# Both gate projections recast as a seven-product (Winograd) 2x2 block multiply, with the weight prefetcher, SBUF pools and host weight layout reworked to carry it

A Trainium2 kernel in Tile, reviewed for correctness before it was run.

## The reference

~~~python
import jax, jax.numpy as jnp
from jax import lax
import numpy as np
D_MODEL = 1024
BATCH = 1
SEQ = 512
DEPTH = 1
CHUNK = 128
RET_HEADS = 4
RET_DK = 128
RET_DV = 256
RET_QK_W = RET_HEADS * RET_DK
RET_V_W = RET_HEADS * RET_DV
SGU_GROUPS = 4
SGU_W = 1024
SGU_GW = SGU_W // SGU_GROUPS
D_FF = 2816
CONV_W = 3
ROPE_BASE = 10000.0
EPS = 1e-6
IN_SPLITS = (RET_QK_W, RET_QK_W, RET_V_W, RET_V_W, SGU_W, SGU_W, D_MODEL, D_MODEL)
IN_W = sum(IN_SPLITS)
kernel_name = "hybrid_retention_sgu_convffn_block"
def _rmsnorm(x, g):
    xf = x.astype(jnp.float32)
    y = xf * lax.rsqrt(jnp.mean(xf * xf, axis=-1, keepdims=True) + EPS)
    return (y * g.astype(jnp.float32)).astype(x.dtype)
def _layernorm(x, g=None, b=None):
    xf = x.astype(jnp.float32)
    mu = jnp.mean(xf, axis=-1, keepdims=True)
    var = jnp.mean(jnp.square(xf - mu), axis=-1, keepdims=True)
    y = (xf - mu) * lax.rsqrt(var + EPS)
    if g is not None:
        y = y * g.astype(jnp.float32) + b.astype(jnp.float32)
    return y.astype(x.dtype)
def _rotary(t):
    S, d = t.shape[1], t.shape[-1]
    half = d // 2
    inv_freq = 1.0 / (ROPE_BASE ** (jnp.arange(half, dtype=jnp.float32) / half))
    ang = jnp.arange(S, dtype=jnp.float32)[:, None] * inv_freq[None, :]
    cos = jnp.cos(ang)[None, :, None, :].astype(t.dtype)
    sin = jnp.sin(ang)[None, :, None, :].astype(t.dtype)
    t1, t2 = t[..., :half], t[..., half:]
    return jnp.concatenate([t1 * cos - t2 * sin, t1 * sin + t2 * cos], axis=-1)
def _to_chunks(t):
    B, S, H, d = t.shape
    return t.reshape(B, S // CHUNK, CHUNK, H, d).transpose(0, 3, 1, 2, 4)
def _from_chunks(t):
    B, H, N, C, d = t.shape
    return t.transpose(0, 2, 3, 1, 4).reshape(B, N * C, H, d)
def _retention_one_direction(q, k, v, log_gamma, strict):
    dt = q.dtype
    idx = jnp.arange(CHUNK, dtype=jnp.float32)
    diff = idx[:, None] - idx[None, :]
    mask = (diff > 0) if strict else (diff >= 0)
    lg = log_gamma[:, None, None]
    dmat = jnp.where(mask[None], jnp.exp(jnp.where(mask, diff, 0.0)[None] * lg), 0.0)
    s = jnp.einsum('bhncd,bhnmd->bhncm', q, k) * dmat[None, :, None].astype(dt)
    intra = jnp.einsum('bhncm,bhnme->bhnce', s, v)
    zeta = jnp.exp((CHUNK - 1.0 - idx)[None, :] * log_gamma[:, None]).astype(dt)
    xi = jnp.exp((idx + 1.0)[None, :] * log_gamma[:, None]).astype(dt)
    decay_c = jnp.exp(CHUNK * log_gamma).astype(dt)[None, :, None, None]
    kv = jnp.einsum('bhnmd,bhnme->nbhde', k, v * zeta[None, :, None, :, None])
    def step(state, kv_n):
        return decay_c * state + kv_n, state
    _, r_prev = lax.scan(step, jnp.zeros_like(kv[0]), kv)
    cross = jnp.einsum('bhncd,nbhde->bhnce', q * xi[None, :, None, :, None], r_prev)
    return intra + cross
def _retention_branch(q, k, v, g, ret_decay_logit, w_ret_o):
    B, S, _ = q.shape
    q = _rotary(q.reshape(B, S, RET_HEADS, RET_DK))
    k = _rotary(k.reshape(B, S, RET_HEADS, RET_DK)) * (RET_DK ** -0.5)
    v = v.reshape(B, S, RET_HEADS, RET_DV)
    log_gamma = jax.nn.log_sigmoid(ret_decay_logit.astype(jnp.float32))
    fwd = _retention_one_direction(_to_chunks(q), _to_chunks(k), _to_chunks(v), log_gamma[0], False)
    qb, kb, vb = (jnp.flip(t, axis=1) for t in (q, k, v))
    bwd = _retention_one_direction(_to_chunks(qb), _to_chunks(kb), _to_chunks(vb), log_gamma[1], True)
    o = _from_chunks(fwd) + jnp.flip(_from_chunks(bwd), axis=1)
    o = _layernorm(o).reshape(B, S, RET_V_W)
    return (o * jax.nn.silu(g)) @ w_ret_o
def _sgu_branch(u, sv, sgu_ln_g, sgu_ln_b, w_spatial, b_spatial, w_sgu_o):
    B, S, _ = u.shape
    u = jax.nn.gelu(u)
    sv = _layernorm(jax.nn.gelu(sv), sgu_ln_g, sgu_ln_b)
    svc = sv.reshape(B, S // CHUNK, CHUNK, SGU_GROUPS, SGU_GW)
    mixed = jnp.einsum('gpq,bnqgc->bnpgc', w_spatial, svc) + b_spatial.T[None, None, :, :, None]
    y = u * mixed.reshape(B, S, SGU_W)
    return y @ w_sgu_o
def _conv_gated_mlp(h, w_up, conv_w, conv_b, w_down):
    hid = h @ w_up
    c = hid.shape[-1]
    hid = lax.conv_general_dilated(
        hid, conv_w.reshape(CONV_W, 1, c), window_strides=(1,),
        padding=((CONV_W // 2, CONV_W // 2),),
        dimension_numbers=('NWC', 'WIO', 'NWC'), feature_group_count=c) + conv_b
    a, b = jnp.split(hid, 2, axis=-1)
    return (jax.nn.gelu(a) * b) @ w_down
def setup_inputs(seed: int = 0) -> dict:
    key = jax.random.key(seed)
    ks = jax.random.split(key, 20)
    f32 = jnp.float32
    nrm = lambda k, shape, s: jax.random.normal(k, shape, f32) * s
    gamma0 = 1.0 - 2.0 ** (-5.0 - np.arange(RET_HEADS, dtype=np.float32))
    logit0 = jnp.asarray(np.log(gamma0) - np.log1p(-gamma0), f32)
    return {
        "x": nrm(ks[0], (BATCH, SEQ, D_MODEL), 1.0),
        "g_pre_mix": 1.0 + nrm(ks[1], (D_MODEL,), 0.05),
        "w_in": nrm(ks[2], (D_MODEL, IN_W), D_MODEL ** -0.5),
        "ret_decay_logit": logit0[None, :] + nrm(ks[3], (2, RET_HEADS), 0.1),
        "sgu_ln_g": 1.0 + nrm(ks[4], (SGU_W,), 0.05),
        "sgu_ln_b": nrm(ks[5], (SGU_W,), 0.02),
        "w_spatial": nrm(ks[6], (SGU_GROUPS, CHUNK, CHUNK), CHUNK ** -0.5),
        "b_spatial": nrm(ks[7], (SGU_GROUPS, CHUNK), 0.02),
        "w_ret_o": nrm(ks[8], (RET_V_W, D_MODEL), RET_V_W ** -0.5),
        "w_sgu_o": nrm(ks[9], (SGU_W, D_MODEL), SGU_W ** -0.5),
        "w_out": nrm(ks[10], (D_MODEL, D_MODEL), D_MODEL ** -0.5),
        "g_post_mix": 1.0 + nrm(ks[11], (D_MODEL,), 0.05),
        "g_pre_ffn": 1.0 + nrm(ks[12], (D_MODEL,), 0.05),
        "w_up": nrm(ks[13], (D_MODEL, 2 * D_FF), D_MODEL ** -0.5),
        "conv_w": nrm(ks[14], (CONV_W, 2 * D_FF), CONV_W ** -0.5),
        "conv_b": nrm(ks[15], (2 * D_FF,), 0.02),
        "w_down": nrm(ks[16], (D_FF, D_MODEL), D_FF ** -0.5),
        "g_post_ffn": 1.0 + nrm(ks[17], (D_MODEL,), 0.05),
    }
def reference(x, g_pre_mix, w_in, ret_decay_logit, sgu_ln_g, sgu_ln_b, w_spatial, b_spatial,
              w_ret_o, w_sgu_o, w_out, g_post_mix, g_pre_ffn, w_up, conv_w, conv_b, w_down,
              g_post_ffn):
    for _ in range(DEPTH):
        h = _rmsnorm(x, g_pre_mix)
        proj = h @ w_in
        q, k, v, g, u, sv, a_ret, a_sgu = jnp.split(proj, list(np.cumsum(IN_SPLITS)[:-1]), axis=-1)
        y_ret = _retention_branch(q, k, v, g, ret_decay_logit, w_ret_o)
        y_sgu = _sgu_branch(u, sv, sgu_ln_g, sgu_ln_b, w_spatial, b_spatial, w_sgu_o)
        merged = jax.nn.sigmoid(a_ret) * y_ret + jax.nn.sigmoid(a_sgu) * y_sgu
        x = x + _rmsnorm(merged @ w_out, g_post_mix)
        h2 = _rmsnorm(x, g_pre_ffn)
        x = x + _rmsnorm(_conv_gated_mlp(h2, w_up, conv_w, conv_b, w_down), g_post_ffn)
    return x
_drawn_inputs = setup_inputs
def setup_inputs(seed=0):
    import zlib
    import numpy as np
    out = dict(_drawn_inputs(seed))
    spreads = {}
    factors = {'sgu_ln_b': 4.193, 'b_spatial': 4.633, 'conv_b': 3.396}
    for name, (base, spread) in spreads.items():
        noise = np.random.default_rng([zlib.crc32(name.encode()), seed]).standard_normal(out[name].shape)
        drawn = base * np.exp(spread * noise) if base else spread * noise
        out[name] = __import__('jax').numpy.asarray(drawn.astype(out[name].dtype))
    for name, factor in factors.items():
        out[name] = (out[name] * factor).astype(out[name].dtype)
    return out
~~~

## The kernel before

This version passed the check below.

~~~python
from contextlib import ExitStack
import numpy as np
import concourse.bass as bass
import concourse.tile as tile
from concourse import mybir
from concourse.masks import make_identity
from concourse._compat import with_exitstack
F32 = mybir.dt.float32
F32R = mybir.dt.float32r
AF = mybir.ActivationFunctionType
ALU = mybir.AluOpType
P = 128
D = 1024
S = 512
NT = S // P
KD = D // P
DFF = 2816
NF = DFF // P
H = 4
DK = 128
DV = 256
EPS = 1e-6
NW = 146
LOOK = 4
WARM = 18
RES_OUT = 6
RES_DOWN = 4
PRE, FFNG, LNG, LNB = 0, 8, 16, 24
CW, CB = 32, 32 + 3 * 2 * NF
NPAR = CB + 2 * NF
@with_exitstack
def tile_block(ctx: ExitStack, tc, xT, x, wall, par, cs, decay, wsp, bsp, gpost, gffn, out):
    nc = tc.nc
    sb = ctx.enter_context(tc.tile_pool(name="sb", bufs=1))
    pp = ctx.enter_context(tc.tile_pool(name="pp", bufs=8, space=bass.MemoryType.PSUM))
    uid = [0]
    def nm(s):
        uid[0] += 1
        return f"{s}_{uid[0]}"
    def blk(dt=F32, n="blk", shape=(P, S)):
        return sb.tile(list(shape), dt, tag="blk", bufs=60, name=nm(n))
    def tmp(n="tmp", shape=(P, S)):
        return sb.tile(list(shape), F32, tag="tmp", bufs=6, name=nm(n))
    def d4(n="d4", shape=(P, D)):
        return sb.tile(list(shape), F32, tag="d4", bufs=5, name=nm(n))
    def small(n, w, bufs=2):
        return sb.tile([P, w], F32, tag=n, bufs=bufs, name=nm(n))
    def ps(shape=(P, S)):
        return pp.tile(list(shape), F32, tag="ps", name=nm("ps"))
    def const(n, shape):
        return sb.tile(list(shape), F32, tag=n, bufs=1, name=n)
    def copy(o, i):
        nc.scalar.activation(out=o, in_=i, func=AF.Copy)
    def as32(t):
        return t.bitcast(F32)
    def split(hi, lo, src):
        copy(hi, src)
        nc.vector.tensor_sub(lo, src, as32(hi))
    w_ready, w_next = {}, [0]
    def w_prep(i):
        raw = sb.tile([P, 1024], F32, tag="raw", bufs=3, name=nm("raw"))
        resident = RES0 <= i < RES1 or i >= NW - RES_DOWN
        if i > 0:
            nc.sync.dma_start(raw, wall[i])
        if resident:
            hi, lo = [], []
            for c in range(2):
                h_, l_ = blk(F32R, "wh"), blk(F32R, "wl")
                split(h_, l_, raw[:, c * S : (c + 1) * S])
                hi.append(h_)
                lo.append(l_)
        else:
            hi = sb.tile([P, 1024], F32R, tag="w4", bufs=9, name=nm("wh"))
            lo = sb.tile([P, 1024], F32R, tag="w4", bufs=9, name=nm("wl"))
            if i == 0:
                pieces = [slice(0, P), slice(P, S), slice(S, 2 * S)]
                for f in pieces:
                    nc.sync.dma_start(raw[:, f], wall[i, :, f])
                    (nc.vector.tensor_copy if f.start == 0 else copy)(hi[:, f], raw[:, f])
                for f in pieces:
                    nc.vector.tensor_sub(lo[:, f], raw[:, f], as32(hi[:, f]))
            else:
                split(hi, lo, raw)
        w_ready[i] = (hi, lo)
    def w_get(look=LOOK):
        i = w_next[0]
        w_next[0] += 1
        for j in range(i, min(i + look + 1, NW)):
            if j not in w_ready:
                w_prep(j)
        return w_ready[i]
    RES1 = NW - 22 - 44
    RES0 = RES1 - RES_OUT
    def mm3(o, ah, al, bh, bl, start, stop):
        nc.tensor.matmul(o, ah, bh, start=start, stop=False)
        nc.tensor.matmul(o, ah, bl, start=False, stop=False)
        nc.tensor.matmul(o, al, bh, start=False, stop=stop)
    part = const("part", [P, NPAR])
    nc.scalar.dma_start(part, par)
    wact = const("wact", [P, 16])
    warm = blk(n="warm", shape=(P, P))
    nc.vector.memset(warm, 0.0)
    w16 = warm.bitcast(mybir.dt.bfloat16)
    copy(wact, warm[:, 0:16])
    def col(i):
        return part[:, i : i + 1]
    xh, xl = [], []
    def load_x(k):
        t = tmp("xT")
        nc.sync.dma_start(t, xT[k])
        h_, l_ = blk(F32R, "xh"), blk(F32R, "xl")
        nc.scalar.activation(out=h_, in_=t, func=AF.Copy, scale=col(PRE + k))
        xh.append(h_)
        xl.append(l_)
        return t
    def x_low(k, t):
        nc.vector.scalar_tensor_tensor(
            out=xl[k], in0=t, scalar=col(PRE + k), in1=as32(xh[k]), op0=ALU.mult, op1=ALU.subtract
        )
    qk = [ps() for _ in range(8)]
    for _ in range(WARM):
        nc.tensor.matmul(qk[7][:, 0 : 2 * P], w16[:, 0:P], w16, start=True, stop=True)
    for k in range(KD):
        xt = load_x(k)
        if k:
            x_low(k, xt)
        wh, wl = w_get(1 if k < 4 else LOOK)
        if k == 0:
            x_low(k, xt)
            for a, b in ((wh, xh), (wl, xh), (wh, xl)):
                for m in range(8):
                    nc.tensor.matmul(
                        qk[m], a[:, m * P : (m + 1) * P], b[0], start=a is wh and b is xh, stop=False
                    )
            continue
        for m in range(8):
            c = slice(m * P, (m + 1) * P)
            mm3(qk[m], wh[:, c], wl[:, c], xh[k], xl[k], False, k == KD - 1)
    ident = const("ident", [P, P])
    make_identity(nc, ident)
    nhalf = const("nhalf", [P, 16])
    nc.gpsimd.memset(nhalf, -0.5)
    ones = const("ones", [P, P])
    nc.gpsimd.memset(ones, 1.0)
    def rsqrt(o, v, scale, w):
        t = small("rs", 16, 4)
        nc.gpsimd.tensor_scalar(
            out=t[:, :w], in0=v, scalar1=scale, scalar2=EPS, op0=ALU.mult, op1=ALU.add
        )
        nc.gpsimd.tensor_tensor(out=o, in0=t[:, :w], in1=nhalf[:, :w], op=ALU.pow)
    ss = const("ss", [P, 16])
    for t in range(NT):
        xt = d4("x0")
        nc.sync.dma_start(xt, x[t])
        nc.scalar.activation(out=xt, in_=xt, func=AF.Square, accum_out=ss[:, t : t + 1])
    rstd = const("rstd", [P, NT])
    rsqrt(rstd, ss[:, :NT], 1.0 / D, NT)
    lgt = const("lgt", [P, 8])
    nc.gpsimd.dma_start(lgt, decay.rearrange("a h -> (a h)")[None, :].to_broadcast([P, 8]))
    la, lb, lc, lg = (const(n, [P, 8]) for n in ("la", "lb", "lc", "lg"))
    v = nc.vector
    v.tensor_scalar(out=la, in0=lgt, scalar1=-1.0, scalar2=None, op0=ALU.mult)
    v.tensor_tensor(out=la, in0=la, in1=lgt, op=ALU.min)
    nc.scalar.activation(out=la, in_=la, func=AF.Exp)
    v.tensor_scalar(out=lb, in0=la, scalar1=2.0, scalar2=None, op0=ALU.add)
    v.reciprocal(out=lb, in_=lb)
    v.tensor_mul(la, la, lb)
    v.tensor_mul(lb, la, la)
    v.tensor_scalar(out=lc, in0=lb, scalar1=1.0 / 21, scalar2=None, op0=ALU.mult)
    for c in range(19, 1, -2):
        v.scalar_tensor_tensor(
            out=lc, in0=lc, scalar=1.0 / c, in1=lb, op0=ALU.add, op1=ALU.mult
        )
    v.scalar_tensor_tensor(out=lc, in0=lc, scalar=1.0, in1=la, op0=ALU.add, op1=ALU.mult)
    v.tensor_scalar(out=lg, in0=lgt, scalar1=0.0, scalar2=None, op0=ALU.min)
    v.scalar_tensor_tensor(
        out=lg, in0=lc, scalar=-2.0, in1=lg, op0=ALU.mult, op1=ALU.add
    )
    v.tensor_scalar(out=lg[:, 4:8], in0=lg[:, 4:8], scalar1=-1.0, scalar2=None, op0=ALU.mult)
    raw = []
    for m in range(8):
        t = blk(n="qkraw")
        if m % 2:
            nc.vector.tensor_copy(t, qk[m])
        else:
            copy(t, qk[m])
        raw.append(t)
    rb = ps()
    for t in range(NT):
        nc.tensor.matmul(
            rb[:, t * P : (t + 1) * P],
            rstd[:, t : t + 1].to_broadcast([P, P]),
            ident,
            start=True,
            stop=True,
        )
    rbc = const("rbc", [P, S])
    copy(rbc, rb)
    csr = d4("cs")
    cosr, sinr = csr[:, :S], csr[:, S:]
    nc.sync.dma_start(cosr, cs[0])
    nc.sync.dma_start(sinr, cs[1])
    v.tensor_mul(cosr, cosr, rbc)
    v.tensor_mul(sinr, sinr, rbc)
    dd, xx = d4("dd"), d4("xx")
    dp, dn, xp, xn = dd[:, :S], dd[:, S:], xx[:, :S], xx[:, S:]
    def iota(o, pattern, base, mult):
        nc.gpsimd.iota(
            o, pattern=pattern, base=base, channel_multiplier=mult,
            allow_small_or_imprecise_dtypes=True,
        )
    def clip(o, i, op):
        v.tensor_scalar(out=o, in0=i, scalar1=0.0, scalar2=None, op0=op)
    iota(dp.rearrange("p (i n) -> p i n", i=2), [[-P, 2], [1, 256]], 0, -1)
    clip(dn, dp, ALU.min)
    clip(dp, dp, ALU.max)
    iota(xp, [[1, S]], -255, 0)
    iota(xn, [[1, S]], -256, 0)
    clip(xp, xp, ALU.max)
    clip(xn, xn, ALU.min)
    ze = const("ze", [P, NT])
    iota(ze[:, 0:2], [[-P, 2]], 255, -1)
    iota(ze[:, 2:4], [[-P, 2]], 0, -1)
    zt = const("zt", [P, H, NT])
    for h in range(H):
        v.tensor_scalar(out=zt[:, h, 0:2], in0=ze[:, 0:2], scalar1=lg[:, h : h + 1], scalar2=None, op0=ALU.mult)
        v.tensor_scalar(out=zt[:, h, 2:4], in0=ze[:, 2:4], scalar1=lg[:, 4 + h : 5 + h], scalar2=None, op0=ALU.mult)
    nc.scalar.activation(out=zt, in_=zt, func=AF.Exp)
    v.tensor_scalar(out=zt, in0=zt, scalar1=DK ** -0.5, scalar2=None, op0=ALU.mult)
    def powers(o, p, n, h):
        v.tensor_scalar(out=o, in0=p, scalar1=lg[:, h : h + 1], scalar2=None, op0=ALU.mult)
        v.scalar_tensor_tensor(
            out=o, in0=n, scalar=lg[:, 4 + h : 5 + h], in1=o, op0=ALU.mult, op1=ALU.add
        )
        nc.scalar.activation(out=o, in_=o, func=AF.Exp)
        return o
    def rotary(m):
        a, b = blk(n="rot"), tmp("rb")
        v.tensor_mul(a, raw[m], cosr)
        v.tensor_mul(b[0:64], raw[m][64:128], sinr[64:128])
        v.tensor_mul(b[64:128], raw[m][0:64], sinr[0:64])
        v.tensor_add(a, a, b)
        return a
    def parts(src, n):
        h_, l_ = blk(F32R, n), blk(F32R, n)
        split(h_, l_, src)
        return h_, l_
    hd = {}
    def prep(h):
        k = rotary(4 + h)
        kp = parts(k, "k")
        q = rotary(h)
        qp = parts(q, "q")
        xi = powers(tmp("xi"), xp, xn, h)
        v.tensor_mul(q, q, xi)
        hd[h] = [qp, kp, parts(q, "qx"), k]
    def k_rows(h):
        k = hd[h][3]
        p = ps()
        for t in range(NT):
            nc.tensor.transpose(p[:, t * P : (t + 1) * P], k[:, t * P : (t + 1) * P], ident)
        kt = tmp("kt")
        v.tensor_mul(
            kt.rearrange("p (t d) -> p t d", t=NT),
            p.rearrange("p (t d) -> p t d", t=NT),
            zt[:, h, :, None].to_broadcast([P, NT, P]),
        )
        hd[h][3] = parts(kt, "kz")
    def t_group():
        acc = [ps() for _ in range(NT)]
        for kp in range(4):
            wh, wl = w_get()
            for t in range(NT):
                c = slice(t * P, (t + 1) * P)
                for kk in range(2):
                    k = 2 * kp + kk
                    f = slice(kk * S, (kk + 1) * S)
                    nc.tensor.matmul(acc[t], xh[k][:, c], wh[:, f], start=k == 0, stop=False)
                    nc.tensor.matmul(acc[t], xh[k][:, c], wl[:, f], start=False, stop=False)
                    nc.tensor.matmul(acc[t], xl[k][:, c], wh[:, f], start=False, stop=k == KD - 1)
            yield acc
    vh, vl = {}, {}
    def v_evac(acc, nh):
        for t in range(NT):
            h_, l_ = blk(F32R, "vh"), blk(F32R, "vl")
            nc.scalar.activation(out=h_, in_=acc[t], func=AF.Copy, scale=rstd[:, t : t + 1])
            v.scalar_tensor_tensor(
                out=l_, in0=acc[t], scalar=rstd[:, t : t + 1], in1=as32(h_),
                op0=ALU.mult, op1=ALU.subtract,
            )
            vh[t, nh], vl[t, nh] = h_, l_
    prep(0)
    for acc in t_group():
        pass
    v_evac(acc, 0)
    o_sb = {}
    mv = const("mv", [P, NT, H, 2])
    orstd = const("orstd", [P, H, NT])
    def scores(h):
        (qh, ql), (kh, kl) = hd[h][:2]
        dec = powers(tmp("dec"), dp, dn, h)
        sm = []
        for c in range(2):
            s = ps()
            n = slice(c * 256, (c + 1) * 256)
            for i in range(2):
                m = slice((2 * c + i) * P, (2 * c + i + 1) * P)
                mm3(s[:, i * 256 : (i + 1) * 256], kh[:, m], kl[:, m], qh[:, n], ql[:, n], True, True)
            m = tmp("sm")
            v.scalar_tensor_tensor(
                out=m, in0=s, scalar=DK ** -0.5, in1=dec, op0=ALU.mult, op1=ALU.mult
            )
            sm.append(parts(m, "sm"))
        return sm
    def states(h):
        nh, e = h // 2, slice((h % 2) * DV, (h % 2 + 1) * DV)
        kh, kl = hd[h][3]
        s = ps()
        for d in range(2):
            for i in range(2):
                t = 2 * d + i
                c = slice(t * P, (t + 1) * P)
                mm3(s[:, d * DV : (d + 1) * DV], kh[:, c], kl[:, c], vh[t, nh][:, e], vl[t, nh][:, e],
                    i == 0, i == 1)
        return parts(s, "st")
    def values(h, sm, st):
        nh, e = h // 2, slice((h % 2) * DV, (h % 2 + 1) * DV)
        xh_, xl_ = hd[h][2]
        for n2 in range(2):
            o = ps()
            for nn in range(2):
                n = 2 * n2 + nn
                oo = o[:, nn * DV : (nn + 1) * DV]
                for i in range(2):
                    c = slice(i * 256 + nn * P, i * 256 + (nn + 1) * P)
                    t = 2 * n2 + i
                    mm3(oo, sm[n2][0][:, c], sm[n2][1][:, c], vh[t, nh][:, e], vl[t, nh][:, e],
                        i == 0, False)
                c = slice(n * P, (n + 1) * P)
                d = slice((1 - n2) * DV, (2 - n2) * DV)
                mm3(oo, xh_[:, c], xl_[:, c], st[0][:, d], st[1][:, d], False, True)
            for nn in range(2):
                n = 2 * n2 + nn
                oo = o[:, nn * DV : (nn + 1) * DV]
                if (n, nh) not in o_sb:
                    o_sb[n, nh] = blk(n="o")
                bs = small("bs", 6, 4)
                v.bn_stats(out=bs, in_=oo)
                v.bn_aggr(out=mv[:, n, h, :], in_=bs)
                copy(o_sb[n, nh][:, e], oo)
        rsqrt(orstd[:, h, :], mv[:, :, h, 1], 1.0, NT)
        for n in range(NT):
            ot = o_sb[n, nh][:, e]
            v.tensor_scalar(
                out=ot, in0=ot, scalar1=mv[:, n, h, 0:1], scalar2=orstd[:, h, n : n + 1],
                op0=ALU.subtract, op1=ALU.mult,
            )
    svz = {}
    sst = const("sst", [P, NT, 2, 6])
    smv = const("smv", [P, NT, 2])
    srstd = const("srstd", [P, NT])
    def sv_evac(acc, nh):
        for t in range(NT):
            z = blk(n="sv")
            nc.scalar.activation(
                out=z, in_=acc[t], func=AF.Gelu_apprx_tanh, scale=rstd[:, t : t + 1]
            )
            v.bn_stats(out=sst[:, t, nh, :], in_=z)
            svz[t, nh] = z
        if nh == 1:
            for t in range(NT):
                v.bn_aggr(out=smv[:, t, :], in_=sst[:, t].rearrange("p a b -> p (a b)"))
            rsqrt(srstd, smv[:, :, 1], 1.0, NT)
    def sv_norm():
        for t in range(NT):
            for q in range(2):
                z = svz[t, q]
                v.tensor_scalar(
                    out=z, in0=z, scalar1=smv[:, t, 0:1], scalar2=srstd[:, t : t + 1],
                    op0=ALU.subtract, op1=ALU.mult,
                )
    ogh, ogl = [], []
    def transposed(src, hi, lo):
        for f in range(4):
            p = ps()
            for t in range(NT):
                nc.tensor.transpose(p[:, t * P : (t + 1) * P], src[t][:, f * P : (f + 1) * P], ident)
            h_, l_ = blk(F32R, "gh"), blk(F32R, "gl")
            split(h_, l_, p)
            hi.append(h_)
            lo.append(l_)
    def g_evac(acc, nh):
        for t in range(NT):
            g = tmp("g")
            nc.scalar.activation(out=g, in_=acc[t], func=AF.Silu, scale=rstd[:, t : t + 1])
            v.tensor_mul(o_sb[t, nh], o_sb[t, nh], g)
        transposed([o_sb[t, nh] for t in range(NT)], ogh, ogl)
    for h in range(H):
        gen = t_group()
        k_rows(h)
        sm = scores(h)
        acc = next(gen)
        st = states(h)
        next(gen)
        if h + 1 < H:
            prep(h + 1)
        values(h, sm, st)
        for _ in gen:
            pass
        (v_evac, sv_evac, sv_evac, g_evac)[h](acc, (1, 0, 1, 0)[h])
    for acc in t_group():
        pass
    sv_norm()
    g_evac(acc, 1)
    def f_block(ah, al, n):
        wh, wl = w_get()
        o = ps()
        for k in range(n):
            c = slice(k * P, (k + 1) * P)
            mm3(o, wh[:, c], wl[:, c], ah[k], al[k], k == 0, k == n - 1)
        return o
    wst = const("wst", [P, S])
    nc.sync.dma_start(wst, wsp)
    bst = blk(n="bst")
    nc.gpsimd.dma_start(bst, bsp.rearrange("g p -> (g p)")[None, :].to_broadcast([P, S]))
    rw = ps()
    nc.tensor.matmul(rw, ones, wst, start=True, stop=True)
    rws = blk(n="rws")
    copy(rws, rw)
    uT = []
    for j in range(KD):
        o = f_block(xh, xl, KD)
        t = blk(n="u")
        v.tensor_mul(t, o, rbc)
        nc.scalar.activation(out=t, in_=t, func=AF.Gelu_apprx_tanh)
        uT.append(t)
    yh, yl = [], []
    for j in range(KD):
        gs = slice((j // 2) * P, (j // 2 + 1) * P)
        add = tmp("add", (P, P))
        v.scalar_tensor_tensor(
            out=add, in0=rws[:, gs], scalar=col(LNB + j), in1=bst[:, gs],
            op0=ALU.mult, op1=ALU.add,
        )
        o = ps()
        for t in range(NT):
            nc.tensor.matmul(
                o[:, t * P : (t + 1) * P],
                svz[t, j // 4][:, (j % 4) * P : (j % 4 + 1) * P],
                wst[:, gs],
                start=True,
                stop=True,
            )
        m = tmp("mix")
        v.scalar_tensor_tensor(
            out=m.rearrange("p (t q) -> p t q", t=NT),
            in0=o.rearrange("p (t q) -> p t q", t=NT),
            scalar=col(LNG + j),
            in1=add[:, None, :].to_broadcast([P, NT, P]),
            op0=ALU.mult,
            op1=ALU.add,
        )
        v.tensor_mul(uT[j], m, uT[j])
        h_, l_ = blk(F32R, "yh"), blk(F32R, "yl")
        split(h_, l_, uT[j])
        yh.append(h_)
        yl.append(l_)
    def gate():
        o = f_block(xh, xl, KD)
        t = tmp("sig")
        v.tensor_mul(t, o, rbc)
        nc.scalar.activation(out=t, in_=t, func=AF.Sigmoid)
        return t
    r = []
    for j in range(KD):
        t = gate()
        o = f_block(ogh, ogl, KD)
        b = blk(n="r")
        v.tensor_mul(b, o, t)
        r.append(b)
    mh, ml = [], []
    for j in range(KD):
        t = gate()
        o = f_block(yh, yl, KD)
        v.tensor_mul(t, o, t)
        nc.gpsimd.tensor_tensor(out=t, in0=t, in1=r[j], op=ALU.add)
        h_, l_ = blk(F32R, "mh"), blk(F32R, "ml")
        split(h_, l_, t)
        mh.append(h_)
        ml.append(l_)
    def bcast(src, n):
        t = d4(n)
        nc.gpsimd.dma_start(t, src[None, :].to_broadcast([P, D]))
        return t
    def d_mms(acc, t, k, last, ah, al, wh, wl, half):
        c = slice(t * P, (t + 1) * P)
        for n in range(2):
            if half:
                bh, bl = wh[n], wl[n]
            else:
                bh, bl = wh[:, n * S : (n + 1) * S], wl[:, n * S : (n + 1) * S]
            nc.tensor.matmul(acc[t][n], ah[k][:, c], bh, start=k == 0, stop=False)
            nc.tensor.matmul(acc[t][n], ah[k][:, c], bl, start=False, stop=False)
            nc.tensor.matmul(acc[t][n], al[k][:, c], bh, start=False, stop=last)
    class Down:
        def __init__(self, ah, al, nk, res):
            self.a, self.nk, self.res = (ah, al), nk, res
            self.acc = [[ps(), ps()] for _ in range(NT)]
            for k in range(nk - res):
                wh, wl = w_get()
                for t in range(NT):
                    for n in range(2):
                        f = slice(n * S, (n + 1) * S)
                        self.mms(t, k, n, wh[:, f], wl[:, f])
            self.held = [w_get() for _ in range(res)]
        def mms(self, t, k, n, bh, bl):
            c = slice(t * P, (t + 1) * P)
            ah, al = self.a[0][k][:, c], self.a[1][k][:, c]
            o = self.acc[t][n]
            nc.tensor.matmul(o, ah, bh, start=k == 0, stop=False)
            nc.tensor.matmul(o, ah, bl, start=False, stop=False)
            nc.tensor.matmul(o, al, bh, start=False, stop=k == self.nk - 1)
        def finish(self, t, n):
            for i, (wh, wl) in enumerate(self.held):
                self.mms(t, self.nk - self.res + i, n, wh[n], wl[n])
            return self.acc[t][n]
    def mean_square(q, i, p):
        j = tmp("junk")
        nc.scalar.activation(out=j, in_=p, func=AF.Square, scale=D ** -0.5, accum_out=q[:, i : i + 1])
    def row_scale(q):
        s_, o = small("qs", 1, 4), small("qr", 1, 4)
        v.scalar_tensor_tensor(
            out=s_, in0=q[:, 0:1], scalar=EPS, in1=q[:, 1:2], op0=ALU.add, op1=ALU.add
        )
        nc.gpsimd.tensor_tensor(out=o, in0=s_, in1=nhalf[:, 0:1], op=ALU.pow)
        return o
    gpm = bcast(gpost, "gpm")
    h2h, h2l, x1 = [], [], []
    for k in range(KD):
        h2h.append(blk(F32R, "h2h"))
        h2l.append(blk(F32R, "h2l"))
    def norms(t, acc):
        xt = d4("x1")
        nc.sync.dma_start(xt, x[t])
        q = small("q", 2, 4)
        for n in range(2):
            mean_square(q, n, acc[n])
        sc = row_scale(q)
        q = small("q", 2, 4)
        for n in range(2):
            f = slice(n * S, (n + 1) * S)
            z = tmp("z")
            v.scalar_tensor_tensor(
                out=z, in0=acc[n], scalar=sc, in1=gpm[:, f], op0=ALU.mult, op1=ALU.mult
            )
            v.tensor_add(xt[:, f], xt[:, f], z)
            mean_square(q, n, xt[:, f])
        x1.append(xt)
        sc = row_scale(q)
        zs = []
        for n in range(2):
            z = tmp("xn")
            v.tensor_scalar(
                out=z, in0=xt[:, n * S : (n + 1) * S], scalar1=sc, scalar2=None, op0=ALU.mult
            )
            zs.append(z)
        return zs
    def turn(t, zs):
        c = slice(t * P, (t + 1) * P)
        for n in range(2):
            p = ps()
            for f in range(4):
                nc.tensor.transpose(p[:, f * P : (f + 1) * P], zs[n][:, f * P : (f + 1) * P], ident)
            for f in range(4):
                k = 4 * n + f
                pf = p[:, f * P : (f + 1) * P]
                nc.scalar.activation(
                    out=h2h[k][:, c], in_=pf, func=AF.Copy, scale=col(FFNG + k)
                )
                v.scalar_tensor_tensor(
                    out=h2l[k][:, c], in0=pf, scalar=col(FFNG + k), in1=as32(h2h[k][:, c]),
                    op0=ALU.mult, op1=ALU.subtract,
                )
    EARLY = 4
    early_w, early_o = [], []
    def early(e, q):
        if q == 0:
            early_w.append(w_get(1))
            early_o.append(ps())
        wh, wl = early_w[e]
        f = slice(q * 256, (q + 1) * 256)
        for k in range(KD):
            c = slice(k * P, (k + 1) * P)
            mm3(early_o[e][:, f], wh[:, c], wl[:, c], h2h[k][:, f], h2l[k][:, f], k == 0, k == KD - 1)
    dn_ = Down(mh, ml, KD, RES_OUT)
    zs = {}
    for t in range(NT):
        acc = [dn_.finish(t, 0)]
        if t > 1:
            turn(t - 2, zs[t - 2])
        acc.append(dn_.finish(t, 1))
        zs[t] = norms(t, acc)
    early(0, 0)
    turn(2, zs[2])
    for e in range(1, EARLY):
        early(e, 0)
    turn(3, zs[3])
    for e in range(EARLY):
        early(e, 1)
    gph, gpl = [], []
    def conv(o, m):
        c = tmp("cv")
        nc.scalar.activation(
            out=c, in_=o, func=AF.Identity, scale=col(CW + 3 * m + 1), bias=col(CB + m)
        )
        v.scalar_tensor_tensor(
            out=c[:, 1:S], in0=o[:, 0 : S - 1], scalar=col(CW + 3 * m), in1=c[:, 1:S],
            op0=ALU.mult, op1=ALU.add,
        )
        v.scalar_tensor_tensor(
            out=c[:, 0 : S - 1], in0=o[:, 1:S], scalar=col(CW + 3 * m + 2), in1=c[:, 0 : S - 1],
            op0=ALU.mult, op1=ALU.add,
        )
        return c
    def gated(ca, cb):
        nc.scalar.activation(out=ca, in_=ca, func=AF.Gelu_apprx_tanh)
        v.tensor_mul(ca, ca, cb)
        h_, l_ = blk(F32R, "fh"), blk(F32R, "fl")
        split(h_, l_, ca)
        gph.append(h_)
        gpl.append(l_)
    for i in range(NF):
        cc = []
        for s_ in range(2):
            e = 2 * i + s_
            o = early_o[e] if e < EARLY else f_block(h2h, h2l, KD)
            cc.append(conv(o, e))
        gated(*cc)
    gpf = bcast(gffn, "gpf")
    dn_ = Down(gph, gpl, NF, RES_DOWN)
    for t in range(NT):
        q = small("q", 2, 4)
        z = sb.tile([P, D], F32, tag="w4", bufs=9, name=nm("z"))
        for n in range(2):
            f = slice(n * S, (n + 1) * S)
            o = dn_.finish(t, n)
            mean_square(q, n, o)
            if n:
                sc = row_scale(q)
            v.tensor_mul(z[:, f], o, gpf[:, f])
        for i, (a, b) in enumerate(((0, 512), (512, 768), (768, 1024)) if t == NT - 1 else ((0, 512), (512, 1024))):
            v.scalar_tensor_tensor(
                out=z[:, a:b], in0=z[:, a:b], scalar=sc, in1=x1[t][:, a:b], op0=ALU.mult, op1=ALU.add
            )
            (nc.sync, nc.scalar)[i % 2].dma_start(out[t, :, a:b], z[:, a:b])
def _parts(a, n, w):
    k = a.shape[0] // P
    return a.reshape(k, P, n, w).transpose(2, 1, 0, 3).reshape(n, P, k * w)
def _rows(a):
    return a.reshape(a.shape[0] // P, P, a.shape[1])
def _pairs(a):
    return a.reshape(4, 2, P, S).transpose(0, 2, 1, 3).reshape(4, P, 2 * S)
def _inter(a, b):
    return np.stack([a, b], 1).reshape(2 * a.shape[0], *a.shape[1:])
def _cols(a):
    return np.ascontiguousarray(a.reshape(-1, P).T)
def _rope():
    half = DK // 2
    inv = (1.0 / (np.float32(10000.0) ** (np.arange(half, dtype=np.float32) / np.float32(half)))).astype(np.float32)
    ang = (np.arange(S, dtype=np.float32)[None, :] * inv[:, None]).astype(np.float32).astype(np.float64)
    c, s = np.cos(ang), np.sin(ang)
    return np.stack([np.concatenate([c, c]), np.concatenate([s, -s])]).astype(np.float32)
def kernel(**inputs):
    import concourse.bacc as bacc
    from concourse.bass_utils import run_bass_kernel_spmd
    i = {k: np.asarray(v_) for k, v_ in inputs.items()}
    x = i["x"][0]
    w = i["w_in"]
    q, k, vv, g, u, sv, ar, asg = np.split(w, [512, 1024, 2048, 3072, 4096, 5120, 6144], axis=1)
    up = i["w_up"]
    wall = np.concatenate([
        _rows(np.concatenate([q, k], 1)),
        _pairs(vv[:, :S]), _pairs(vv[:, S:]),
        _pairs(sv[:, :S]), _pairs(sv[:, S:]),
        _pairs(g[:, :S]), _pairs(g[:, S:]),
        _parts(u, 8, P),
        _inter(_parts(ar, 8, P), _parts(i["w_ret_o"], 8, P)),
        _inter(_parts(asg, 8, P), _parts(i["w_sgu_o"], 8, P)),
        _rows(i["w_out"]),
        _inter(_parts(up[:, :DFF], NF, P), _parts(up[:, DFF:], NF, P)),
        _rows(i["w_down"]),
    ])
    assert wall.shape == (NW, P, 1024)
    cw = i["conv_w"].reshape(3, 2, NF, P).transpose(3, 2, 1, 0).reshape(P, -1)
    cb = i["conv_b"].reshape(2, NF, P).transpose(2, 1, 0).reshape(P, -1)
    par = np.concatenate([
        _cols(i["g_pre_mix"]), _cols(i["g_pre_ffn"]), _cols(i["sgu_ln_g"]), _cols(i["sgu_ln_b"]), cw, cb,
    ], 1)
    arrays = {
        "xT": x.T.reshape(KD, P, S),
        "x": x.reshape(NT, P, D),
        "wall": wall,
        "par": par,
        "cs": _rope(),
        "decay": i["ret_decay_logit"],
        "wsp": i["w_spatial"].transpose(2, 0, 1).reshape(P, S),
        "bsp": i["b_spatial"],
        "gpost": i["g_post_mix"],
        "gffn": i["g_post_ffn"],
    }
    arrays = {n: np.ascontiguousarray(a) for n, a in arrays.items()}
    nc = bacc.Bacc("TRN2", target_bir_lowering=False, num_devices=1)
    args = [
        nc.dram_tensor(n, a.shape, mybir.dt.from_np(a.dtype), kind="ExternalInput").ap()
        for n, a in arrays.items()
    ]
    o = nc.dram_tensor("out", (NT, P, D), F32, kind="ExternalOutput").ap()
    with tile.TileContext(nc) as tc:
        tile_block(tc, *args, o)
    r = run_bass_kernel_spmd(nc, [arrays], core_ids=[0])
    return r.results[0]["out"].reshape(1, S, D)
~~~

## The change

The two gate projections, `a_ret` and `a_sgu`, are computed for pairs of 128-column blocks with seven half-size products instead of eight. Tokens and the contraction dimension are each cut in two. Sums of weight halves are formed on chip from raw blocks, and combined activations are prepared once from `xT`. To make room, the `d4` pool is folded into a 70-slot `blk` tag, the DMA scratch is cut to 4 KiB, and weight prefetch now runs over a list of units of different sizes.

~~~diff
--- before.py
+++ after.py
@@ -20,9 +20,11 @@
 DK = 128
 DV = 256
 EPS = 1e-6
 NW = 146
+GATE0, GATE1 = 40, 72
 LOOK = 4
+NBLK = 70
 WARM = 18
 RES_OUT = 6
 RES_DOWN = 4
 PRE, FFNG, LNG, LNB = 0, 8, 16, 24
@@ -37,13 +39,13 @@
     def nm(s):
         uid[0] += 1
         return f"{s}_{uid[0]}"
     def blk(dt=F32, n="blk", shape=(P, S)):
-        return sb.tile(list(shape), dt, tag="blk", bufs=60, name=nm(n))
+        return sb.tile(list(shape), dt, tag="blk", bufs=NBLK, name=nm(n))
     def tmp(n="tmp", shape=(P, S)):
         return sb.tile(list(shape), F32, tag="tmp", bufs=6, name=nm(n))
-    def d4(n="d4", shape=(P, D)):
-        return sb.tile(list(shape), F32, tag="d4", bufs=5, name=nm(n))
+    def halves(n):
+        return [blk(n=n), blk(n=n)]
     def small(n, w, bufs=2):
         return sb.tile([P, w], F32, tag=n, bufs=bufs, name=nm(n))
     def ps(shape=(P, S)):
         return pp.tile(list(shape), F32, tag="ps", name=nm("ps"))
@@ -55,11 +57,27 @@
         return t.bitcast(F32)
     def split(hi, lo, src):
         copy(hi, src)
         nc.vector.tensor_sub(lo, src, as32(hi))
-    w_ready, w_next = {}, [0]
-    def w_prep(i):
-        raw = sb.tile([P, 1024], F32, tag="raw", bufs=3, name=nm("raw"))
+    RES1 = NW - 22 - 44
+    RES0 = RES1 - RES_OUT
+    units = []
+    i = 0
+    while i < NW:
+        if GATE0 <= i < GATE1:
+            units += [("B11", i), ("B21", i), ("T1", i), ("T2", i), ("blk", i + 2), ("T3", i), ("blk", i + 3)]
+            units += [("T4", i), ("B22", i)]
+            i += 4
+        else:
+            units.append(("blk", i))
+            i += 1
+    w_ready, w_pos, w_held, w_raw = {}, [0, 0], [0], {}
+    def raw_tile():
+        return sb.tile([P, 1024], F32, tag="raw", bufs=5, name=nm("raw"))
+    def slot(n, at=0):
+        return sb.tile([P, 1088], F32R, tag="w4", bufs=9, name=nm(n))[:, at : at + 1024]
+    def w_block(i):
+        raw = raw_tile()
         resident = RES0 <= i < RES1 or i >= NW - RES_DOWN
         if i > 0:
             nc.sync.dma_start(raw, wall[i])
         if resident:
@@ -69,10 +87,9 @@
                 split(h_, l_, raw[:, c * S : (c + 1) * S])
                 hi.append(h_)
                 lo.append(l_)
         else:
-            hi = sb.tile([P, 1024], F32R, tag="w4", bufs=9, name=nm("wh"))
-            lo = sb.tile([P, 1024], F32R, tag="w4", bufs=9, name=nm("wl"))
+            hi, lo = slot("wh"), slot("wl")
             if i == 0:
                 pieces = [slice(0, P), slice(P, S), slice(S, 2 * S)]
                 for f in pieces:
                     nc.sync.dma_start(raw[:, f], wall[i, :, f])
@@ -80,18 +97,40 @@
                 for f in pieces:
                     nc.vector.tensor_sub(lo[:, f], raw[:, f], as32(hi[:, f]))
             else:
                 split(hi, lo, raw)
-        w_ready[i] = (hi, lo)
+        return hi, lo
+    def w_form(form, i):
+        if form == "B11":
+            a, b = raw_tile(), raw_tile()
+            nc.sync.dma_start(a, wall[i])
+            nc.sync.dma_start(b, wall[i + 1])
+            w_raw["B11"], w_raw["B12"] = a[:, :S], a[:, S:]
+            w_raw["B22"], w_raw["B21"] = b[:, :S], b[:, S:]
+        elif form == "T1":
+            t = raw_tile()
+            w_raw["T1"], w_raw["T2"], w_raw["T3"], w_raw["T4"] = t[:, :S], t[:, S:], w_raw["B12"], t[:, S:]
+            nc.vector.tensor_add(w_raw["T1"], w_raw["B11"], w_raw["B12"])
+            nc.vector.tensor_add(w_raw["T3"], w_raw["B12"], w_raw["B22"])
+            nc.gpsimd.tensor_tensor(out=w_raw["T2"], in0=w_raw["T1"], in1=w_raw["B22"], op=ALU.add)
+        elif form == "T4":
+            nc.gpsimd.tensor_tensor(out=w_raw["T4"], in0=w_raw["T2"], in1=w_raw["B21"], op=ALU.add)
+        w = slot("wf", 16)
+        split(w[:, :S], w[:, S:], w_raw[form])
+        return w[:, :S], w[:, S:]
+    def w_size(u):
+        return 2 if u[0] == "blk" else 1
     def w_get(look=LOOK):
-        i = w_next[0]
-        w_next[0] += 1
-        for j in range(i, min(i + look + 1, NW)):
-            if j not in w_ready:
-                w_prep(j)
-        return w_ready[i]
-    RES1 = NW - 22 - 44
-    RES0 = RES1 - RES_OUT
+        i = w_pos[0]
+        w_pos[0] += 1
+        room = 2 * look + (2 if units[i][0] == "blk" else 0)
+        n = sum(w_size(u) for u in units[i : w_pos[1]])
+        while w_pos[1] < len(units) and (w_pos[1] <= i or n + w_size(units[w_pos[1]]) <= max(room, 9 if look == LOOK else 0)):
+            u = units[w_pos[1]]
+            w_ready[w_pos[1]] = w_block(u[1]) if u[0] == "blk" else w_form(*u)
+            w_pos[1] += 1
+            n += w_size(u)
+        return w_ready.pop(i)
     def mm3(o, ah, al, bh, bl, start, stop):
         nc.tensor.matmul(o, ah, bh, start=start, stop=False)
         nc.tensor.matmul(o, ah, bl, start=False, stop=False)
         nc.tensor.matmul(o, al, bh, start=False, stop=stop)
@@ -137,23 +176,28 @@
             c = slice(m * P, (m + 1) * P)
             mm3(qk[m], wh[:, c], wl[:, c], xh[k], xl[k], False, k == KD - 1)
     ident = const("ident", [P, P])
     make_identity(nc, ident)
+    ones = const("ones", [P, P])
+    nc.gpsimd.memset(ones, 1.0)
+    wst = const("wst", [P, S])
     nhalf = const("nhalf", [P, 16])
     nc.gpsimd.memset(nhalf, -0.5)
-    ones = const("ones", [P, P])
-    nc.gpsimd.memset(ones, 1.0)
     def rsqrt(o, v, scale, w):
         t = small("rs", 16, 4)
         nc.gpsimd.tensor_scalar(
             out=t[:, :w], in0=v, scalar1=scale, scalar2=EPS, op0=ALU.mult, op1=ALU.add
         )
         nc.gpsimd.tensor_tensor(out=o, in0=t[:, :w], in1=nhalf[:, :w], op=ALU.pow)
     ss = const("ss", [P, 16])
     for t in range(NT):
-        xt = d4("x0")
-        nc.sync.dma_start(xt, x[t])
-        nc.scalar.activation(out=xt, in_=xt, func=AF.Square, accum_out=ss[:, t : t + 1])
+        for n in range(2):
+            xt = blk(n="x0")
+            nc.sync.dma_start(xt, x[t, :, n * S : (n + 1) * S])
+            nc.scalar.activation(
+                out=xt, in_=xt, func=AF.Square, accum_out=ss[:, 4 * n + t : 4 * n + t + 1]
+            )
+    nc.vector.tensor_add(ss[:, :NT], ss[:, :NT], ss[:, NT : 2 * NT])
     rstd = const("rstd", [P, NT])
     rsqrt(rstd, ss[:, :NT], 1.0 / D, NT)
     lgt = const("lgt", [P, 8])
     nc.gpsimd.dma_start(lgt, decay.rearrange("a h -> (a h)")[None, :].to_broadcast([P, 8]))
@@ -195,16 +239,14 @@
             stop=True,
         )
     rbc = const("rbc", [P, S])
     copy(rbc, rb)
-    csr = d4("cs")
-    cosr, sinr = csr[:, :S], csr[:, S:]
+    cosr, sinr = halves("cs")
     nc.sync.dma_start(cosr, cs[0])
     nc.sync.dma_start(sinr, cs[1])
     v.tensor_mul(cosr, cosr, rbc)
     v.tensor_mul(sinr, sinr, rbc)
-    dd, xx = d4("dd"), d4("xx")
-    dp, dn, xp, xn = dd[:, :S], dd[:, S:], xx[:, :S], xx[:, S:]
+    (dp, dn), (xp, xn) = halves("dd"), halves("xx")
     def iota(o, pattern, base, mult):
         nc.gpsimd.iota(
             o, pattern=pattern, base=base, channel_multiplier=mult,
             allow_small_or_imprecise_dtypes=True,
@@ -418,9 +460,84 @@
         for k in range(n):
             c = slice(k * P, (k + 1) * P)
             mm3(o, wh[:, c], wl[:, c], ah[k], al[k], k == 0, k == n - 1)
         return o
-    wst = const("wst", [P, S])
+    T0, T1 = slice(0, 256), slice(256, 512)
+    forms = {n: [] for n in ("S1", "S2", "S4")}
+    def x_forms(k):
+        a, b = tmp("xa"), tmp("xb")
+        for t, j in ((a, k), (b, k + 4)):
+            nc.sync.dma_start(t, xT[j])
+            nc.scalar.activation(out=t, in_=t, func=AF.Copy, scale=col(PRE + j))
+        s_ = tmp("xs")
+        v.tensor_sub(s_[:, T0], a[:, T1], b[:, T1])
+        v.tensor_sub(s_[:, T1], s_[:, T0], a[:, T0])
+        h_, l_ = blk(F32R, "sh"), blk(F32R, "sl")
+        split(h_, l_, s_)
+        forms["S1"].append((h_[:, T0], l_[:, T0]))
+        forms["S2"].append((h_[:, T1], l_[:, T1]))
+        if k % 2 == 0:
+            forms["s4"] = blk(F32R, "sh"), blk(F32R, "sl")
+        h_, l_ = (t[:, (T0, T1)[k % 2]] for t in forms["s4"])
+        v.tensor_add(s_[:, T0], b[:, T0], s_[:, T1])
+        split(h_, l_, s_[:, T0])
+        forms["S4"].append((h_, l_))
+    def x_form3(k):
+        a = tmp("xa")
+        nc.sync.dma_start(a, xT[k])
+        v.tensor_sub(a[:, T0], a[:, T0], a[:, T1])
+        nc.scalar.activation(out=xh[k][:, T1], in_=a[:, T0], func=AF.Copy, scale=col(PRE + k))
+        v.scalar_tensor_tensor(
+            out=xl[k][:, T1], in0=a[:, T0], scalar=col(PRE + k), in1=as32(xh[k][:, T1]),
+            op0=ALU.mult, op1=ALU.subtract,
+        )
+    class Pair:
+        def __init__(self):
+            self.b = [ps() for _ in range(3)]
+            self.t = [tmp("p0"), tmp("p1")]
+        def product(self, b, act, first):
+            wh, wl = w_get()
+            o = self.b[b][:, T0]
+            for k in range(4):
+                c = slice(k * P, (k + 1) * P)
+                h_, l_ = act(k)
+                for n, (w_, a_) in enumerate(((wh, h_), (wh, l_), (wl, h_))):
+                    nc.tensor.matmul(
+                        o, w_[:, c], a_, start=first and k == n == 0, stop=k == 3 and n == 2,
+                        skip_group_check=True,
+                    )
+            return o
+        @staticmethod
+        def x(first, t):
+            return lambda k: (xh[first + k][:, t], xl[first + k][:, t])
+        @staticmethod
+        def s(n):
+            return lambda k: forms[n][k]
+        def part1(self):
+            c0, c1 = self.t
+            o = self.product(0, self.x(0, T0), True)
+            copy(c0[:, T0], o)
+            o = self.product(1, self.x(4, T0), True)
+            v.tensor_add(c0[:, T0], o, c0[:, T0])
+            self.product(2, self.s("S1"), True)
+            o = self.product(0, self.s("S2"), False)
+            copy(c1[:, T0], o)
+            v.tensor_mul(c0[:, T0], c0[:, T0], rbc[:, T0])
+        def part2(self):
+            c0, c1 = self.t
+            o = self.product(0, self.x(0, T1), False)
+            copy(c1[:, T1], o)
+            v.tensor_sub(c1[:, T1], self.b[2][:, T0], c1[:, T1])
+        def part3(self, func):
+            c0, c1 = self.t
+            o = self.product(0, self.x(4, T1), False)
+            v.tensor_mul(c0[:, T1], o, rbc[:, T1])
+            nc.scalar.activation(out=c0, in_=c0, func=func)
+            o = self.product(2, self.s("S4"), False)
+            v.tensor_sub(c1[:, T0], o, c1[:, T0])
+            v.tensor_mul(c1, c1, rbc)
+            nc.scalar.activation(out=c1, in_=c1, func=func)
+            return c0, c1
     nc.sync.dma_start(wst, wsp)
     bst = blk(n="bst")
     nc.gpsimd.dma_start(bst, bsp.rearrange("g p -> (g p)")[None, :].to_broadcast([P, S]))
     rw = ps()
@@ -433,8 +550,12 @@
         t = blk(n="u")
         v.tensor_mul(t, o, rbc)
         nc.scalar.activation(out=t, in_=t, func=AF.Gelu_apprx_tanh)
         uT.append(t)
+        if j % 2:
+            x_forms(j // 2)
+    for k in range(4):
+        x_form3(k)
     yh, yl = [], []
     for j in range(KD):
         gs = slice((j // 2) * P, (j // 2 + 1) * P)
         add = tmp("add", (P, P))
@@ -464,45 +585,35 @@
         h_, l_ = blk(F32R, "yh"), blk(F32R, "yl")
         split(h_, l_, uT[j])
         yh.append(h_)
         yl.append(l_)
-    def gate():
-        o = f_block(xh, xl, KD)
-        t = tmp("sig")
-        v.tensor_mul(t, o, rbc)
-        nc.scalar.activation(out=t, in_=t, func=AF.Sigmoid)
+    def gated_pair(ah, al):
+        p = Pair()
+        p.part1()
+        o = [f_block(ah, al, KD)]
+        p.part2()
+        o.append(f_block(ah, al, KD))
+        return zip(o, p.part3(AF.Sigmoid))
+    r = []
+    for j in range(KD // 2):
+        for o, t in gated_pair(ogh, ogl):
+            b = blk(n="r")
+            v.tensor_mul(b, o, t)
+            r.append(b)
+    mh, ml = [], []
+    for j in range(KD // 2):
+        for i, (o, t) in enumerate(gated_pair(yh, yl)):
+            v.tensor_mul(t, o, t)
+            nc.gpsimd.tensor_tensor(out=t, in0=t, in1=r[2 * j + i], op=ALU.add)
+            h_, l_ = blk(F32R, "mh"), blk(F32R, "ml")
+            split(h_, l_, t)
+            mh.append(h_)
+            ml.append(l_)
+    def bcast(src, n):
+        t = halves(n)
+        for i in range(2):
+            nc.gpsimd.dma_start(t[i], src[None, i * S : (i + 1) * S].to_broadcast([P, S]))
         return t
-    r = []
-    for j in range(KD):
-        t = gate()
-        o = f_block(ogh, ogl, KD)
-        b = blk(n="r")
-        v.tensor_mul(b, o, t)
-        r.append(b)
-    mh, ml = [], []
-    for j in range(KD):
-        t = gate()
-        o = f_block(yh, yl, KD)
-        v.tensor_mul(t, o, t)
-        nc.gpsimd.tensor_tensor(out=t, in0=t, in1=r[j], op=ALU.add)
-        h_, l_ = blk(F32R, "mh"), blk(F32R, "ml")
-        split(h_, l_, t)
-        mh.append(h_)
-        ml.append(l_)
-    def bcast(src, n):
-        t = d4(n)
-        nc.gpsimd.dma_start(t, src[None, :].to_broadcast([P, D]))
-        return t
-    def d_mms(acc, t, k, last, ah, al, wh, wl, half):
-        c = slice(t * P, (t + 1) * P)
-        for n in range(2):
-            if half:
-                bh, bl = wh[n], wl[n]
-            else:
-                bh, bl = wh[:, n * S : (n + 1) * S], wl[:, n * S : (n + 1) * S]
-            nc.tensor.matmul(acc[t][n], ah[k][:, c], bh, start=k == 0, stop=False)
-            nc.tensor.matmul(acc[t][n], ah[k][:, c], bl, start=False, stop=False)
-            nc.tensor.matmul(acc[t][n], al[k][:, c], bh, start=False, stop=last)
     class Down:
         def __init__(self, ah, al, nk, res):
             self.a, self.nk, self.res = (ah, al), nk, res
             self.acc = [[ps(), ps()] for _ in range(NT)]
@@ -539,30 +650,30 @@
     for k in range(KD):
         h2h.append(blk(F32R, "h2h"))
         h2l.append(blk(F32R, "h2l"))
     def norms(t, acc):
-        xt = d4("x1")
-        nc.sync.dma_start(xt, x[t])
+        xt = halves("x1")
+        for n in range(2):
+            nc.sync.dma_start(xt[n], x[t, :, n * S : (n + 1) * S])
         q = small("q", 2, 4)
         for n in range(2):
             mean_square(q, n, acc[n])
         sc = row_scale(q)
         q = small("q", 2, 4)
         for n in range(2):
-            f = slice(n * S, (n + 1) * S)
             z = tmp("z")
             v.scalar_tensor_tensor(
-                out=z, in0=acc[n], scalar=sc, in1=gpm[:, f], op0=ALU.mult, op1=ALU.mult
+                out=z, in0=acc[n], scalar=sc, in1=gpm[n], op0=ALU.mult, op1=ALU.mult
             )
-            v.tensor_add(xt[:, f], xt[:, f], z)
-            mean_square(q, n, xt[:, f])
+            v.tensor_add(xt[n], xt[n], z)
+            mean_square(q, n, xt[n])
         x1.append(xt)
         sc = row_scale(q)
         zs = []
         for n in range(2):
             z = tmp("xn")
             v.tensor_scalar(
-                out=z, in0=xt[:, n * S : (n + 1) * S], scalar1=sc, scalar2=None, op0=ALU.mult
+                out=z, in0=xt[n], scalar1=sc, scalar2=None, op0=ALU.mult
             )
             zs.append(z)
         return zs
     def turn(t, zs):
@@ -639,19 +750,20 @@
     gpf = bcast(gffn, "gpf")
     dn_ = Down(gph, gpl, NF, RES_DOWN)
     for t in range(NT):
         q = small("q", 2, 4)
-        z = sb.tile([P, D], F32, tag="w4", bufs=9, name=nm("z"))
+        z = sb.tile([P, 1088], F32, tag="w4", bufs=9, name=nm("z"))[:, :D]
         for n in range(2):
             f = slice(n * S, (n + 1) * S)
             o = dn_.finish(t, n)
             mean_square(q, n, o)
             if n:
                 sc = row_scale(q)
-            v.tensor_mul(z[:, f], o, gpf[:, f])
+            v.tensor_mul(z[:, f], o, gpf[n])
         for i, (a, b) in enumerate(((0, 512), (512, 768), (768, 1024)) if t == NT - 1 else ((0, 512), (512, 1024))):
             v.scalar_tensor_tensor(
-                out=z[:, a:b], in0=z[:, a:b], scalar=sc, in1=x1[t][:, a:b], op0=ALU.mult, op1=ALU.add
+                out=z[:, a:b], in0=z[:, a:b], scalar=sc, in1=x1[t][a // S][:, a % S : a % S + b - a],
+                op0=ALU.mult, op1=ALU.add,
             )
             (nc.sync, nc.scalar)[i % 2].dma_start(out[t, :, a:b], z[:, a:b])
 def _parts(a, n, w):
     k = a.shape[0] // P
@@ -661,8 +773,15 @@
 def _pairs(a):
     return a.reshape(4, 2, P, S).transpose(0, 2, 1, 3).reshape(4, P, 2 * S)
 def _inter(a, b):
     return np.stack([a, b], 1).reshape(2 * a.shape[0], *a.shape[1:])
+def _two(a):
+    b = _parts(a, 8, P).reshape(4, 2, P, 2, S)
+    return np.stack([
+        np.concatenate([b[:, 0, :, 0], b[:, 1, :, 0]], -1), np.concatenate([b[:, 1, :, 1], b[:, 0, :, 1]], -1),
+    ], 1)
+def _gates(a, w):
+    return np.concatenate([_two(a), _parts(w, 8, P).reshape(4, 2, P, 1024)], 1).reshape(16, P, 1024)
 def _cols(a):
     return np.ascontiguousarray(a.reshape(-1, P).T)
 def _rope():
     half = DK // 2
@@ -683,10 +802,10 @@
         _pairs(vv[:, :S]), _pairs(vv[:, S:]),
         _pairs(sv[:, :S]), _pairs(sv[:, S:]),
         _pairs(g[:, :S]), _pairs(g[:, S:]),
         _parts(u, 8, P),
-        _inter(_parts(ar, 8, P), _parts(i["w_ret_o"], 8, P)),
-        _inter(_parts(asg, 8, P), _parts(i["w_sgu_o"], 8, P)),
+        _gates(ar, i["w_ret_o"]),
+        _gates(asg, i["w_sgu_o"]),
         _rows(i["w_out"]),
         _inter(_parts(up[:, :DFF], NF, P), _parts(up[:, DFF:], NF, P)),
         _rows(i["w_down"]),
     ])
@@ -708,9 +827,9 @@
         "gpost": i["g_post_mix"],
         "gffn": i["g_post_ffn"],
     }
     arrays = {n: np.ascontiguousarray(a) for n, a in arrays.items()}
-    nc = bacc.Bacc("TRN2", target_bir_lowering=False, num_devices=1)
+    nc = bacc.Bacc("TRN2", target_bir_lowering=False, num_devices=1, dynamic_dma_scratch_size=4096)
     args = [
         nc.dram_tensor(n, a.shape, mybir.dt.from_np(a.dtype), kind="ExternalInput").ap()
         for n, a in arrays.items()
     ]
~~~

## The check

The check is the build for the chip, then a run in the instruction-level simulator with its race detector on. The run must end, and the outputs must be finite and agree with the reference within bounds. The ways it can end:

A. it passes
B. a data race: two accesses to the same memory (SBUF, PSUM or DRAM) that nothing orders, a PSUM bank conflict among them
C. a semaphore race: a wait that different increments can meet, or an increment or clear that is not ordered with a wait and can change what the wait sees
D. deadlock or hang: instructions wait on each other for ever, whether the build finds the cycle, the simulator stops, or the run times out
E. NaN or inf turns up in an output or on the way
F. wrong values: finite, but they differ from the reference by more than the check allows
G. a read of memory that was never written or still holds another tile's data, or an access out of bounds
H. the build refuses the kernel: no space, an operand or instruction that the hardware rules do not allow, or a check of the builder such as low-precision accumulation
I. the chip stops the program with an error

## The review, before the run

**Algebra.** Let A = [a b; c d] (token halves by K halves) and B = [e f; g h].
- Activations: `x_forms` gives S1 = c-d, S2 = c-d-a, S4 = b+S2. `x_form3` gives S3 = a-c.
- Weights: T1 = e+f, T2 = T1+h, T3 = f+h, T4 = T2+g.
- U2 = ae+S2·T2. U3 = U2+S3·T3 reduces to ce-de-df-dh.
- U3+d·T4 = ce+dg, S1·T1-U3 = cf+dh, and S1·T1+S4·h-U2 = af+bh.
- These match `part1` to `part3`, signs included.

**Unit order.** Units are issued as B11, B21, T1, T2, blk, T3, blk, T4, B22. `part1`, `f_block`, `part2`, `f_block`, `part3` consume them in that order. On the host, `_two` packs B11|B12 then B22|B21, as `w_raw` unpacks them. `_gates` yields 16 blocks, so `NW` stays 146.

**In-place edits.**
- T3 overwrites B12 after T1 has read it, both on VectorE. T4 overwrites T2 after T2's `split`. Tile tracks both.
- `x_form3` overwrites `xh[k][:, T1]` for k<4 after the last u `f_block`. Later readers want S3 there. `xh[4..7]` are untouched, so `x(4, T1)` is still d.

**PSUM.** Each `ps()` is one bank. The first product on b0, b1 and b2 starts a group. Later ones use `start=False` in the same bank with no start between, so the written-bits stay set and the products add. Every read follows a `stop`, and Tile orders it before the next accumulation. VectorE takes one PSUM operand at a time. A pair uses 3+2 banks out of 8.

**blk, 70 slots, in program order.**
- Retention peaks near 62, inside `prep(2)`.
- After u: xh/xl 16 + sv 8 + og 16 + bst/rws 2 + uT 8 + forms 12 = 62. The y loop peaks at 67.
- The ret gates reach 60 + 8 `r` = 68.
- The last sgu pair, with resident block 74 prefetched, holds 62. xh/xl, forms and yh/yl then free up.
- First `Down`: 16 + 24 + 2 + 16 + 8 = 66.
- FFN end: 44 + 16 + 8 = 68. Second `Down`: 44 + 8 + gpf 2 + resident 16 = 70 exactly, with h2h already dead.

**w4, 9 slots.** A form as current unit is limited to 9. A block allows 10, so the last prefetched tile waits for the current unit's matmuls. Those matmuls do not depend on it. The old code also asked for 10 of 9.

**raw, 5 slots.** A group holds a, b, t and one transient block, so 4. The next group's `B11` comes after `B22` in order.

**tmp, 6 slots.** A pair holds 2, `x_forms` 3.

**Space.** Bytes per partition: 70·2048 + 6·2048 + 5·4096 + 9·4352 = 215296. Constants and small tiles add about 7650, giving about 222950. The Trainium skill's SBUF page gives 224 KiB active less the descriptor scratch. With 4096 bytes of scratch that is 225280, so it fits by about 2.3 KB. With the default 16 KiB scratch it would not fit. The old version was equally tight, about 212450 of about 212,800.

**SWDGE with the small scratch.** GpSimd issues six small broadcast DMAs, at most 128 rows each. By the skill's DMA page a 128-partition transfer needs about nine descriptors a side per engine, small against a 4 KiB ring.

**Other checks found safe.**
- `ss` columns `4*n+t` are all written before the add.
- `x1[t][a // S]` slices match all the store splits.
- `forms["s4"]` halves are both written before use.
- `slot("wf", 16)` stays within 1088 and is fully written before it is read.
- `w_get(1)` still prefetches one block.

**Numerics.** The forms are fp32 sums of at most four terms, then hi/lo split with three products. Cancellation costs a small factor, and a sigmoid follows.

**Least trusted place.** `dynamic_dma_scratch_size=4096` with the enlarged pools: the build passes only if the allocator honours that size. After it comes the exact fit of 70 `blk` slots in the second `Down`.

Chances: A 0.78, B 0.03, C 0.01, D 0.05, E 0.01, F 0.04, G 0.02, H 0.05, I 0.01.

Forecast: A

## The result

The version passed the check. It also gave the right result on a Trainium2 chip.

## Why

**The seven products.** Call the token-by-K activation blocks a, b, c, d, and the weight blocks e, f, g, h.
- `x_forms` builds c-d, c-d-a and b+(c-d-a). `x_form3` leaves a-c in `xh[k][:, T1]` for k below 4.
- `w_form` builds e+f, e+f+h, f+h and e+f+h+g.
- Bank 0 holds in turn ae, then U2 = ce+cf+ch-de-df-dh-af-ah, then U3 = ce-de-df-dh, then ce+dg.
- Bank 2 holds (c-d)(e+f), later plus (b+c-d-a)h. Less U3 the first gives cf+dh. Less U2 the second gives af+bh.
- One wrong sign in `x_forms`, or `w_raw["B22"], w_raw["B21"]` swapped against `_two`, would have given finite wrong gates.

**The row scale.** The forms mix tokens of both halves, so a per-token factor applied beforehand would have to be carried by every operand alike. `xh` and the forms carry only `col(PRE + k)`, which depends on the channel. In the gate pairs the token factor `rbc` multiplies only finished outputs, as in `v.tensor_mul(c1, c1, rbc)`. Applying `rbc` to U2 or U3 alone before the subtractions would break the cancellation, because the bank 2 sum on the other side of the subtraction carries no such factor.

**Accumulation across reads.** `start=first and k == n == 0` sets the start flag only on the first matmul of each bank. Later products add, because the written-bits of those 256 columns stay set. A start on every product would have replaced U2 by S2·T2 alone. Each partial sum is read out before the next product enters the bank, for example by `copy(c1[:, T0], o)`, or in bank 2 by the `tensor_sub` of `part2`. Tile orders that read before the later write by bank.

**In-place reuse.**
- `w_raw["T3"]` is B12's memory. B12 is never a product itself, and its last use elsewhere is the add into T1, one line earlier on VectorE.
- `w_raw["T4"]` overwrites T2. T2's `split` precedes T4 in `units`.
- The `x_form3` loop follows the last u `f_block`, the last reader of the original `xh[k][:, T1]`. Moved before that loop, it would have fed S3 to the u projection.

**Slots.**
- `raw` needs three tiles for a group plus transient blocks, out of 5. The next `B11` is prepared only after `B22`.
- The window in `w_get` may ask for 10 `w4` tiles of 9. The tenth waits for the current unit's matmuls. Those come later in code than the prefetch, but need nothing from it, so the build finds an order.
- In the second `Down`, `blk` needs 44 + 8 + 2 + 16 = 70, the value of `NBLK`. Block 142, the first resident one, is prefetched at the `w_get` of block 138. By then every reader of `h2h` and `h2l` stands earlier in the code, so their 16 slots can come free.

**Space.** The large tags take 143360 + 12288 + 20480 + 39168 = 215296 bytes per partition. With roughly 7500 for the rest the sum is near 223000. Against 224 KiB it fits only because `dynamic_dma_scratch_size=4096` leaves 225280. A 16 KiB carveout would leave about 212,800, less than the large tags alone.

**Not settled.** No run with a part left out is shown, so none of these slips was tried (not run). The allocator's exact total is not printed. The code does not say why a `w4` slot is 1088 wide, or why forms start at column 16. The size of the numerical error is not shown, only that it stayed within bounds.

## On a chip

The Trainium skill's page on debugging hangs lists too many descriptors for the Pool queue's carveout as a cause of hangs. The reported run on a Trainium2 chip gave the right result, which rules this out for these six DMAs. It says nothing about other shapes, and no timing is shown.

## The review in hindsight

The forecast was right. Two steps decided it: the expansion of all seven products against `part1` to `part3`, which ruled out a wrong sign or a wrong pairing of blocks, and the byte count "it fits by about 2.3 KB", which tied the bigger pools to the smaller DMA scratch.

One count was short. "The last sgu pair, with resident block 74 prefetched, holds 62" stops one block early. At the last `B22` the window holds 1 + 2 + 2 + 2 = 7, and 7 + 2 does not exceed 9, so block 75 is prepared too. That makes 66, and 70 once the pair's four `mh`/`ml` tiles are added with nothing yet freed. It still fits, but with no slot spare in that reckoning. Stepping `w_get` through the last group would have shown it.

The row scale was not discussed, although the forms mix tokens of both halves. That no `rbc` factor is put on one side of a subtraction alone is as necessary to the result as the signs are.

Naming the scratch size as the least trusted place was sound: the space budget depends on it.

## What to carry to other kernels

When a block product is recast with fewer multiplications, expand every output by symbols, and check that any factor which varies across the mixed blocks is either carried by every operand alike or applied after the last cancellation. For a running sum carried through one PSUM bank, check that only the sum's first matmul has the start flag and that each partial sum that is needed is read before the next product enters. When a prefetcher counts in units of different sizes, step its window over the last group and the following stage, then add the slots. When pools grow against a shrunken reserve, sum the bytes with the reserve at both sizes.
